# A change to a kernel

A Trainium2 kernel in Tile. Each change is traced through the code before it is run; then its result is given, and at the end why.

## The inputs

From the reference program:

~~~python
D_MODEL = 1024
BATCH = 1
SEQ = 512
DEPTH = 1
DEC_BATCH = 8
DEC_SEQ = 1
PAST_LEN = 2048
PAGE_SIZE = 128
RET_DK = 256
RET_HEADS = D_MODEL // RET_DK
RET_DV = 2 * RET_DK
RET_QK = RET_HEADS * RET_DK
RET_V = RET_HEADS * RET_DV
RET_CHUNK = 128
ROPE_BASE = 10000.0
ATT_GROUPS = ((128, 1), (512, 4), (2048, 16))
N_GROUPS = len(ATT_GROUPS)
ATT_HPG = 4
ATT_HD = 128
ATT_HEADS = N_GROUPS * ATT_HPG
ATT_W = ATT_HEADS * ATT_HD
ATT_OUT = ATT_HPG * ATT_HD
ATT_STREAM_WIN = 128
FFN_HIDDEN = -(-8 * D_MODEL // (3 * 256)) * 256
EPS = 1e-6
IN_WIDTHS = (RET_QK, RET_QK, RET_V, RET_V, ATT_W, ATT_W, ATT_W, D_MODEL, D_MODEL)
IN_TOTAL = sum(IN_WIDTHS)
IN_SPLIT_IDX = tuple(int(c) for c in np.cumsum(IN_WIDTHS)[:-1])
kernel_name = "retnet_longnet_gated_hybrid"
_drawn_inputs = setup_inputs
def setup_inputs(seed: int = 0) -> dict:
    key = jax.random.key(seed)
    ks = jax.random.split(key, 16)
    nrm = jax.random.normal
    f32 = jnp.float32
    return {
        "x_prompt": nrm(ks[0], (BATCH, SEQ, D_MODEL), f32),
        "x_sample": nrm(ks[1], (DEC_BATCH, DEC_SEQ, D_MODEL), f32),
        "state_ret": 0.1 * nrm(ks[2], (DEPTH, DEC_BATCH, RET_HEADS, RET_DK, RET_DV), f32),
        "cache_kv_w128": nrm(ks[3], (DEPTH, DEC_BATCH, min(ATT_GROUPS[0][0], PAST_LEN), 2, ATT_HPG, ATT_HD), f32),
        "cache_kv_w512": nrm(ks[4], (DEPTH, DEC_BATCH, min(ATT_GROUPS[1][0], PAST_LEN), 2, ATT_HPG, ATT_HD), f32),
        "cache_kv_w2048": nrm(ks[5], (DEPTH, DEC_BATCH, min(ATT_GROUPS[2][0], PAST_LEN), 2, ATT_HPG, ATT_HD), f32),
        "ln1_g": 1.0 + 0.02 * nrm(ks[6], (DEPTH, D_MODEL), f32),
        "w_in": nrm(ks[7], (DEPTH, D_MODEL, IN_TOTAL), f32) * D_MODEL ** -0.5,
        "ret_gn_g": 1.0 + 0.02 * nrm(ks[8], (DEPTH, RET_V), f32),
        "w_pa": nrm(ks[9], (DEPTH, RET_V, D_MODEL), f32) * RET_V ** -0.5,
        "w_pb": nrm(ks[10], (DEPTH, ATT_OUT, D_MODEL), f32) * ATT_OUT ** -0.5,
        "w_o": nrm(ks[11], (DEPTH, D_MODEL, D_MODEL), f32) * D_MODEL ** -0.5,
        "ln2_g": 1.0 + 0.02 * nrm(ks[12], (DEPTH, D_MODEL), f32),
        "w_ffn_in": nrm(ks[13], (DEPTH, D_MODEL, 2 * FFN_HIDDEN), f32) * D_MODEL ** -0.5,
        "w_ffn_out": nrm(ks[14], (DEPTH, FFN_HIDDEN, D_MODEL), f32) * FFN_HIDDEN ** -0.5,
        "lnf_g": 1.0 + 0.02 * nrm(ks[15], (D_MODEL,), f32),
    }
def setup_inputs(seed=0):
    import zlib
    import numpy as np
    out = dict(_drawn_inputs(seed))
    spreads = {}
    factors = {'ret_gn_g': 8.0,
     'ln2_g': 4.059,
     'lnf_g': 8.016,
     'cache_kv_w128': 4.132,
     'cache_kv_w512': 4.227,
     'cache_kv_w2048': 4.32}
    for name, (base, spread) in spreads.items():
        noise = np.random.default_rng([zlib.crc32(name.encode()), seed]).standard_normal(out[name].shape)
        drawn = base * np.exp(spread * noise) if base else spread * noise
        out[name] = __import__('jax').numpy.asarray(drawn.astype(out[name].dtype))
    for name, factor in factors.items():
        out[name] = (out[name] * factor).astype(out[name].dtype)
    return out
~~~

## The kernel

This version passes the check below. Parts that the changes do not touch are left out, as marked.

~~~python
from collections import deque
from contextlib import ExitStack
import concourse.bass as bass
import concourse.tile as tile
from concourse import mybir
from concourse._compat import with_exitstack
F32 = mybir.dt.float32
F32R = mybir.dt.float32r
AF = mybir.ActivationFunctionType
ALU = mybir.AluOpType
AX = mybir.AxisListType
PSUM = bass.MemoryType.PSUM
DRAM = bass.MemoryType.DRAM
EPS = 1e-6
T, NS, C, D = 512, 8, 520, 1024
HF, HT = 260, 256
RH, DK, DV = 4, 256, 512
AH, HD = 4, 128
DILS = (1, 4, 16)
NFF = 22
NSUB = 194
GAMMA = [1.0 - 2.0 ** (-5.0 - h) for h in range(RH)]
# ... lines 23 to 28 left out
):
# ... lines 30 to 33 left out
    V, A, G_, PE, SP = nc.vector, nc.scalar, nc.gpsimd, nc.tensor, nc.sync
    cpool = ctx.enter_context(tc.tile_pool(name="cpool", bufs=1))
    wpool = ctx.enter_context(tc.tile_pool(name="wpool", bufs=3))
    bpool = ctx.enter_context(tc.tile_pool(name="bpool", bufs=1))
    dpool = ctx.enter_context(tc.tile_pool(name="dpool", bufs=1, space=DRAM))
    pmain = ctx.enter_context(tc.tile_pool(name="pmain", bufs=2, space=PSUM))
    pside = ctx.enter_context(tc.tile_pool(name="pside", bufs=3, space=PSUM))
    ctx.enter_context(tc.manual_schedule())
    def open_pool(name, side):
        return tc.alloc_tile_pool(name=name, bufs=1, side=side, reuse_waits="tile")
    def halves(ap):
        return ap.rearrange("p (f c) -> p f c", f=2)
    def tokv(ap):
        return halves(ap)[:, :, :HT]
    def smpv(ap):
        return halves(ap)[:, :, HT:HF]
    def tcol(t):
        return t + (4 if t >= HT else 0)
    def f32(ap):
        return ap.bitcast(F32)
    rp = open_pool("rp", "right")
    vec = cpool.tile([128, 40], F32, name="vec")
    warm = cpool.tile([128, 1], F32, name="warm")
# ... lines 57 to 59 left out
    om = rp.tile([128, NS, 32], F32, name="om")
    G_.memset(om, 0.0)
    G_.memset(om.rearrange("p b m -> p (b m)")[:, ::33], 1.0)
    xa = rp.tile([128, 4, C], F32, tag="g", name="xa")
    xb = [rp.tile([128, C], F32, tag="st", bufs=8, name=f"xb{i}") for i in range(4)]
    xraw = [xa[:, k, :] for k in range(4)] + xb
    cst = cpool.tile([128, 276], F32, name="cst")
# ... lines 67 to 75 left out
    delayed = []
    def later(n, fn):
        delayed.append([n, fn])
    def run_delayed(all_=False):
        for e in list(delayed):
            e[0] -= 1
            if all_ or e[0] <= 0:
                delayed.remove(e)
                e[1]()
    def step(name):
        q = tracks[name]
        while q:
            try:
                next(q[0])
                return
            except StopIteration:
                q.popleft()
    def pump():
        run_delayed()
        for name in pattern[tick[0] % len(pattern)]:
            step(name)
        tick[0] += 1
    def drain(name=None, all_=True):
        for nm in (name,) if name else ("P", "S"):
            while tracks[nm]:
                run_delayed()
                step(nm)
        if not name:
            run_delayed(True)
    def push(name, gen):
        tracks[name].append(gen)
        return gen
    def finish(name, gen):
        while gen in tracks[name]:
            run_delayed()
            step(name)
    raw, split = {}, {}
    NRAW = 4
    def load_sub(s):
        if s < NSUB:
            raw[s] = wpool.tile([128, 1024], F32, tag="raw", bufs=NRAW, name=f"raw{s}")
            SP.dma_start(raw[s], wall[s])
    def split_sub(s):
        if s >= NSUB or s in split:
            return
        r = raw.pop(s)
        h = wpool.tile([128, 1024], F32R, tag="wh", name=f"wh{s}")
        l = wpool.tile([128, 1024], F32R, tag="wl", name=f"wl{s}")
        A.activation(h, r, AF.Copy)
        split[s] = (h, l)
        def low():
            V.tensor_tensor(l, r, f32(h), op=ALU.subtract)
            load_sub(s + NRAW)
        later(2, low)
    tr = rp.tile([128, 2, C], F32, name="tr")
    for s in range(2):
        raw[s] = wpool.tile([128, 1024], F32, tag="raw", bufs=NRAW, name=f"raw{s}")
# ... lines 133 to 147 left out
    def product(pm, n, k, nk, src, fs):
        h, l = split[n // 8]
        j = n % 8
        wh, wl = h[:, j * 128:(j + 1) * 128], l[:, j * 128:(j + 1) * 128]
        xh, xl = src(k)
        for w, x, first, last in ((wh, xh, k == 0, False), (wh, xl, False, False), (wl, xh, False, k == nk - 1)):
            for f in fs:
                PE.matmul(pm[:, f, :HF], w, x[:, f * HF:(f + 1) * HF], start=first, stop=last)
    def unit(nk, src, evac=None):
        pm = pmain.tile([128, 2, 512], F32, tag="pm", name="pm")
        for k in range(nk):
            n = pos[0]
            pos[0] += 1
            if n % 8 == 0:
                for s in range(3):
                    split_sub(n // 8 + s)
            product(pm, n, k, nk, src, (0, 1))
            pump()
        if evac:
            evac(pm[:, :, :HF])
        return pm[:, :, :HF]
    def sbank(name="sp"):
        return pside.tile([128, 512], F32, tag="s", name=name)
    def abank(name="acc"):
        return pside.tile([128, 512], F32, tag="acc", bufs=1, name=name)
    def pe_T(out, in_, n=128):
        PE.transpose(out, in_, ident[:n, :n])
    BL = 65
    def rstd_rows(pool, ssq, rows, ncol, n, tag):
        v = pool.tile([128, 8], F32, tag=tag + "v", bufs=2, name="v")
        V.tensor_scalar(v[:rows, :ncol], ssq, 1.0 / n, EPS, op0=ALU.mult, op1=ALU.add)
        r = pool.tile([128, 8], F32, tag=tag + "r", bufs=2, name="r")
        G_.tensor_tensor(r[:rows, :ncol], v[:rows, :ncol], mhalf[:rows].to_broadcast([rows, ncol]), op=ALU.pow)
        return r
    def bcast_cols(out, r, rows, ncol):
        for j in range(ncol):
            PE.matmul(out[:, j, :], r[:rows, j:j + 1].to_broadcast([rows, 128]), ident[:rows, :rows],
                      start=True, stop=True)
    X0 = bpool.tile([128, 16, C], F32R, tag="bg", name="X0")
    X = bpool.tile([128, 16, C], F32R, tag="bx", name="X")
    def tmp(name="t"):
        return rp.tile([128, C], F32, tag="t", bufs=6, name=name)
    sp = sbank("warmup")
    for i in range(5):
        PE.matmul(sp[:, :256], om[:, :4, :].rearrange("p b m -> p (b m)"), om.rearrange("p b m -> p (b m)"), start=True,
                  stop=True)
    def x0_split(k):
        A.activation(X0[:, k, :], xraw[k], AF.Copy, scale=g1v[:, k:k + 1])
        V.scalar_tensor_tensor(X0[:, 8 + k, :], xraw[k], g1v[:, k:k + 1], f32(X0[:, k, :]), op0=ALU.mult,
                               op1=ALU.subtract)
    for s in range(2):
        split[s] = tuple(wpool.tile([128, 1024], F32R, tag=t, name=f"{t}{s}") for t in ("wh", "wl"))
    def w_split(s, i):
        q = slice(512 * i, 512 * i + 512)
        (h, l), r = split[s], raw[s]
        A.activation(h[:, q], r[:, q], AF.Copy)
        V.tensor_tensor(l[:, q], r[:, q], f32(h[:, q]), op=ALU.subtract)
    for i in range(2):
        if i:
# ... lines 207 to 216 left out
    rs1 = rp.tile([128, C], F32, tag="rs", name="rs1")
    sqa = rp.tile([128, 2, C], F32, tag="kth", name="sqa")
# ... lines 219 to 223 left out
    def gen_norm1():
        for _ in range(13):
# ... lines 226 to 229 left out
        for k in range(5, 8):
            sqs.append(tmp("sq"))
            A.activation(sqs[-1], xraw[k], AF.Square)
        yield
        for sq in sqs + [sqa[:, 0, :]]:
            V.tensor_tensor(ss, ss, sq, op=ALU.add)
        for _ in range(9):
            yield
        sp = sbank()
        for j in range(8):
            PE.matmul(sp[:BL, j:j + 1], ss[:, BL * j:BL * j + BL], ones1, start=True, stop=True)
        yield
        r = rstd_rows(rp, sp[:BL, :8], BL, 8, D, "n1")
        for _ in range(6):
            yield
        sps = (sbank(), sbank())
        for f in range(2):
            bcast_cols(sps[f][:, :HF].rearrange("p (j c) -> p j c", c=BL), r[:, 4 * f:4 * f + 4], BL, 4)
        yield
        for f in range(2):
            V.tensor_copy(rs1[:, f * HF:(f + 1) * HF], sps[f][:, :HF])
    def norm_rot(tens, which):
        for t, rv in ((tens[which], tokv(rs1)), (tens[which + "s"], smpv(rs1))):
            for i in range(2):
                G_.tensor_tensor(halves(t[:, i, :]), halves(t[:, i, :]), rv, op=ALU.mult)
    def gen_xnorm():
        def parts(k, xn):
            A.activation(X[:, k, :], xn, AF.Copy)
            later(2, lambda: V.tensor_tensor(X[:, 8 + k, :], xn, f32(X[:, k, :]), op=ALU.subtract))
        last = None
        for k in range(9):
            if k < 8:
                xn = tmp("xn")
                A.activation(xn, xraw[k], AF.Copy, scale=g1v[:, k:k + 1])
                G_.tensor_tensor(xn, xn, rs1, op=ALU.mult)
                yield
            if k:
                parts(k - 1, last)
                yield
            last = xn
    def x0src(k):
        return X0[:, k, :], X0[:, 8 + k, :]
    def xsrc(k):
        return X[:, k, :], X[:, 8 + k, :]
    SCO = (0, 512, 896, 1152)
    scs = [rp.tile([128, 1408], F32R, name=f"sc{i}") for i in range(2)]
    for i in range(2):
        G_.memset(f32(scs[i][:, 1152:1280]), 0.0)
    rd = [dpool.tile([1, T], F32, name=f"rd{h}") for h in range(RH)]
    vd = [dpool.tile([8, DV], F32, name=f"vd{h}") for h in range(RH)]
    for h in range(RH):
        Dt = rp.tile([128, T], F32, tag="Dt", bufs=1, name="Dt")
        A.dma_start(Dt, dmat[:, h, :])
        tens = {}
        def rot(which):
            st = {}
            cosv, sinv = halves(tr[:, 0, :]), halves(tr[:, 1, :])
            def ev0(pm):
                a, b = tmp("ra"), tmp("rb")
                V.tensor_tensor(halves(a), pm, cosv, op=ALU.mult)
                V.tensor_tensor(halves(b), pm, sinv, op=ALU.mult)
                st["a"], st["b"] = a, b
            def ev1(pm):
                a, b = st["a"], st["b"]
                full = rp.tile([128, 2, T], F32, tag=which + "T", name=which + "T")
                smp = rp.tile([128, 2, NS], F32, tag=which + "s", bufs=2, name=which + "s")
                c = tmp("rc")
                V.tensor_tensor(halves(c), pm, sinv, op=ALU.mult)
                d = tmp("rd")
                V.tensor_tensor(halves(d), pm, cosv, op=ALU.mult)
                for i, (u, w, op) in enumerate(((a, c, ALU.subtract), (b, d, ALU.add))):
                    V.tensor_tensor(halves(full[:, i, :]), tokv(u), tokv(w), op=op)
                    V.tensor_tensor(halves(smp[:, i, :]), smpv(u), smpv(w), op=op)
                if which == "k":
                    V.tensor_scalar(smp, smp, DK ** -0.5, None, op0=ALU.mult)
                tens[which], tens[which + "s"] = full, smp
            return ev0, ev1
        def gen_scores(h, tens, Dt):
            kt = [rp.tile([128, 4, DK], F32R, tag="kt" + i, name="kt" + i) for i in "hl"]
            tens["kt"] = kt
            q, k = tens["q"], tens["k"]
            for _ in range(3 if h else 8):
                yield
            for jb in range(4):
                n = T - 128 * jb
                sp = sbank()
                for dt in range(2):
                    PE.matmul(sp[:, :n], k[:, dt, jb * 128:(jb + 1) * 128], q[:, dt, jb * 128:], start=dt == 0,
                              stop=dt == 1)
                yield
                t = tmp("sc")
                o = SCO[jb] + (128 if jb == 3 else 0)
                hi, lo = scs[0][:, o:o + n], scs[1][:, o:o + n]
                V.tensor_tensor(t[:, :n], sp[:, :n], Dt[:, :n], op=ALU.mult)
                A.activation(hi, t[:, :n], AF.Copy)
                later(2, lambda hi=hi, lo=lo, t=t, n=n: V.tensor_tensor(lo, t[:, :n], f32(hi), op=ALU.subtract))
            for jp in range(2):
                sp = sbank()
                for i in range(2):
                    for dt in range(2):
                        jb = 2 * jp + i
                        pe_T(sp[:, i * 256 + dt * 128:i * 256 + dt * 128 + 128], k[:, dt, jb * 128:(jb + 1) * 128])
                yield
                for i in range(2):
                    jb = 2 * jp + i
                    A.activation(kt[0][:, jb, :], sp[:, i * 256:(i + 1) * 256], AF.Copy, scale=kdec[:, h, jb:jb + 1])
                yield
                for i in range(2):
                    jb = 2 * jp + i
                    V.scalar_tensor_tensor(kt[1][:, jb, :], sp[:, i * 256:(i + 1) * 256], kdec[:, h, jb:jb + 1],
                                           f32(kt[0][:, jb, :]), op0=ALU.mult, op1=ALU.subtract)
        def gen_vT(h, c, vT, tens):
            yield
            sp = sbank()
            for jb in range(4):
                pe_T(sp[:, jb * 128:(jb + 1) * 128], vT[:, tcol(128 * jb):tcol(128 * jb) + 128])
            yield
            spv = sp.rearrange("p (j c) -> p j c", j=4)
            hi, lo = (v[:, :, c * 128:(c + 1) * 128] for v in tens["v"])
            A.activation(hi, spv, AF.Copy)
            yield
            V.tensor_tensor(lo, spv, f32(hi), op=ALU.subtract)
        def gen_out(h, tens):
            v, kt = tens["v"], tens["kt"]
            three = ((0, 0), (0, 1), (1, 0))
            acc = rp.tile([128, T], F32, tag="rs", name="ssa")
            for c in range(4):
                sp = sbank()
                for jb in range(4):
                    i0 = min(jb * 128, HT)
                    for x, y in three:
                        PE.matmul(sp[:, i0:], v[x][:, jb, c * 128:(c + 1) * 128], scs[y][:, SCO[jb]:SCO[jb] + T - i0],
                                  start=jb == 0 and x == y, stop=jb == 3 and x == 1)
                    if jb == 0:
                        yield
                yield
                A.activation(tokv(GT[:, 4 * h + c, :]), halves(sp), AF.Copy)
                if c == 0:
                    A.activation(acc, sp, AF.Square)
                else:
                    sq = tmp("sq")
                    A.activation(sq[:, :T], sp, AF.Square)
                    later(2, lambda sq=sq: G_.tensor_tensor(acc, acc, sq[:, :T], op=ALU.add))
            for dt in range(2):
                sp = sbank()
                for jb in range(4):
                    for x, y in three:
                        PE.matmul(sp, kt[x][:, jb, dt * 128:(dt + 1) * 128], v[y][:, jb, :], start=jb == 0 and x == y,
                                  stop=jb == 3 and x == 1)
                    if jb % 2:
                        yield
                sf = tmp("sf")
                A.activation(sf[:, :DV], sp, AF.Copy)
                yield
                later(2, lambda sf=sf, dt=dt: SP.dma_start(s_p[0, 0, h, dt * 128:(dt + 1) * 128, :], sf[:, :DV]))
            sp = sbank()
            for j in range(4):
                PE.matmul(sp[:, j:j + 1], acc[:, j * 128:(j + 1) * 128], ones1, start=True, stop=True)
            yield
            r = rstd_rows(rp, sp[:, :4], 128, 4, DV, "gn")
            rs = rp.tile([128, T], F32, tag="rs", name="rs")
            yield
            SP.dma_start(rd[h].rearrange("o (j p) -> p (o j)", p=128), r[:, :4])
            SP.dma_start(rs, rd[h].to_broadcast([128, T]))
            for _ in range(4):
                yield
            for c in range(4):
                o = tokv(GT[:, 4 * h + c, :])
                V.scalar_tensor_tensor(o, o, gnv[:, 4 * h + c:4 * h + c + 1], halves(rs), op0=ALU.mult, op1=ALU.mult)
                yield
                G_.tensor_tensor(o, o, tokv(tens["g"][:, c, :]), op=ALU.mult)
                yield
        def gen_sample(h, tens):
            qs, ks, vs = tens["qs"], tens["ks"], tens["vs"]
            sp = sbank()
            for c in range(4):
                pe_T(sp[:NS, c * 128:(c + 1) * 128], vs[:, c, :])
            yield
            vrow = tmp("vrow")
            V.tensor_copy(vrow[:NS, :DV], sp[:NS, :])
            vbs, sts = {}, {}
            def load_state(i):
                if i < 2 * NS:
                    sts[i] = rp.tile([128, DV], F32, tag="st", bufs=8, name="st")
                    SP.dma_start(sts[i], state[0, i // 2, h, i % 2 * 128:i % 2 * 128 + 128, :])
            def load_v(b):
                if b < NS:
                    vbs[b] = rp.tile([128, DV], F32, tag="vb", bufs=2, name="vb")
                    SP.dma_start(vbs[b], vd[h][b:b + 1, :].to_broadcast([128, DV]))
            kvs = {}
            def outer(i):
                if i < 2 * NS:
                    b, dt = divmod(i, 2)
                    kvs[i] = tmp("kv")
                    A.activation(kvs[i][:, :DV], vbs[b], AF.Copy, scale=ks[:, dt, b:b + 1])
            ys = {}
            def store(i):
                SP.dma_start(s_s[0, i // 2, h, i % 2 * 128:i % 2 * 128 + 128, :], sts[i])
                later(6, lambda: load_state(i + 8))
            def first(i):
                b = i // 2
                ys[b] = rp.tile([128, DV], F32, tag="y", bufs=4, name="y")
                A.activation(ys[b], sts[i], AF.Copy, scale=qs[:, 0, b:b + 1])
                later(2, lambda: store(i))
            def second(i):
                b = i // 2
                V.scalar_tensor_tensor(ys[b], sts[i], qs[:, 1, b:b + 1], ys[b], op0=ALU.mult, op1=ALU.add)
                later(2, lambda: store(i))
            for i in range(2):
                load_state(i)
            yield
            SP.dma_start(vd[h], vrow[:NS, :DV])
            load_v(0)
            load_v(1)
            for i in range(2, 8):
                load_state(i)
            acc = abank("oacc")
            for _ in range(6):
                yield
            outer(0)
            yield
            for i in range(2 * NS):
                b, dt = divmod(i, 2)
                outer(i + 1)
                V.scalar_tensor_tensor(sts[i], sts[i], GAMMA[h], kvs.pop(i)[:, :DV], op0=ALU.mult, op1=ALU.add)
                if dt:
                    load_v(b + 2)
                later(1, lambda i=i, f=second if dt else first: f(i))
                yield
                if i % 8 == 7:
                    yield
                    yield
                    for bb in range(b - 3, b + 1):
                        j = bb % 4
                        PE.matmul(acc[32 * j:32 * j + 32, :], om[:, bb, :], ys[bb], start=b == 3, stop=b == NS - 1,
                                  tile_position=(0, 32 * j), skip_group_check=True)
                    yield
            oa = tmp("oa")
            V.tensor_copy(oa[:, :DV], acc)
            yield
            sp = sbank()
            for c in range(4):
                PE.matmul(sp[:, c * 8:(c + 1) * 8], oa[:, c * 128:(c + 1) * 128], bones[:, :NS], start=True, stop=True)
            yield
            os_ = rp.tile([128, 2, 32], F32, tag="os", name="os")
            V.tensor_copy(os_[:, 0, :], sp[:, :32])
            V.tensor_tensor(os_[:, 1, :], os_[:, 0, :], os_[:, 0, :], op=ALU.mult)
            yield
            sp = sbank()
            PE.matmul(sp[:, :32], ones1.to_broadcast([128, 128]), os_[:, 1, :], start=True, stop=True)
            yield
            ss = rp.tile([128, NS], F32, tag="ss", bufs=1, name="ss")
            V.tensor_reduce(ss, sp[:, :32].rearrange("p (c b) -> p b c", c=4), AX.X, ALU.add)
            r = rstd_rows(rp, ss, 128, NS, DV, "gs")
            yield
            yield
            for c in range(4):
                o = os_[:, 0, c * 8:(c + 1) * 8]
                V.scalar_tensor_tensor(o, o, gnv[:, 4 * h + c:4 * h + c + 1], r, op0=ALU.mult, op1=ALU.mult)
                V.tensor_tensor(smpv(GT[:, 4 * h + c, :]), o.rearrange("p (f b) -> p f b", f=2),
                                tens["gs"][:, c, :].rearrange("p (f b) -> p f b", f=2), op=ALU.mult)
                if c % 2:
                    yield
        src = x0src if h == 0 else xsrc
        for which in ("q", "k"):
            e0, e1 = rot(which)
            if h == 0 and which == "q":
                pattern[:] = ["P"]
                push("P", gen_norm1())
                pms = [pmain.tile([128, 2, 512], F32, tag="pm", name="pm") for _ in range(2)]
                for u, k in [(u, k) for k in range(4) for u in range(2)] + [(u, k) for u in range(2) for k in range(4, 8)]:
                    product(pms[u], 8 * u + k, k, 8, src, (0, 1))
                    if u and k == 4:
                        split_sub(2)
                    pump()
                    if k == 7:
                        (e0, e1)[u](pms[u][:, :, :HF])
                pos[0] = 16
            elif h == 0:
                unit(8, src, e0)
                p1 = unit(8, src)
                drain("P")
                e1(p1)
                norm_rot(tens, "q")
                norm_rot(tens, "k")
                push("S", gen_xnorm())
                pattern[:] = ["P", "S"]
            else:
                unit(8, src, e0)
                unit(8, src, e1)
        push("P", gen_scores(h, tens, Dt))
        tens["v"] = [rp.tile([128, 4, DV], F32R, tag="v" + i, bufs=1, name="v" + i) for i in "hl"]
        tens["vs"] = rp.tile([128, 4, NS], F32, tag="vs", bufs=2, name="vs")
        for c in range(4):
            def ev_v(pm, c=c):
                vT = tmp("vT")
                if h == 0:
                    V.tensor_tensor(halves(vT), pm, halves(rs1), op=ALU.mult)
                    V.tensor_copy(halves(tens["vs"][:, c, :]), smpv(vT))
                else:
                    A.activation(halves(vT), pm, AF.Copy)
                    V.tensor_copy(halves(tens["vs"][:, c, :]), pm[:, :, HT:HF])
                push("P", gen_vT(h, c, vT, tens))
            unit(8, src, ev_v)
        if h:
            finish("P", go)
        else:
            drain("S")
        if h == 0:
            GT = bpool.tile([128, 16, C], F32, tag="bg", name="GT")
        go = push("P", gen_out(h, tens))
        if h:
            finish("S", gs)
        gs = push("S", gen_sample(h, tens))
        tens["g"] = rp.tile([128, 4, C], F32, tag="g", bufs=1, name="g")
        tens["gs"] = rp.tile([128, 4, NS], F32, tag="gs", bufs=2, name="gs")
        for c in range(4):
            def ev_g(pm, c=c, tens=tens):
                g = tens["g"][:, c, :]
                A.activation(halves(g), pm, AF.Silu)
                later(1, lambda: V.tensor_copy(halves(tens["gs"][:, c, :]), smpv(g)))
            unit(8, xsrc, ev_g)
    sgp = [None, None]
    SG = {}
    GC = ((0, 1, 2), (3, 4, 5, 6, 7))
    def open_gates(i):
        sgp[i] = open_pool(f"sg{i}", "left")
        n = len(GC[i])
        t = sgp[i].tile([128, 2 * n, C], F32, name=f"SG{i}")
        for j, c in enumerate(GC[i]):
            SG[0, c], SG[1, c] = t[:, j, :], t[:, n + j, :]
    def gate(c, w):
        def ev_gate(pm, s=SG[w, c]):
            A.activation(halves(s), pm, AF.Tanh, scale=0.5)
            later(1, lambda: V.tensor_scalar(s, s, 0.5, 0.5, op0=ALU.mult, op1=ALU.add))
        unit(8, xsrc, ev_gate)
    open_gates(0)
    for c in GC[0]:
        for w in range(2):
            gate(c, w)
    drain()
    rp.release()
    olp = open_pool("olp", "left")
    OT = olp.tile([128, 2, AH, C], F32R, name="OT")
    sT = olp.tile([128, 3, 3, 128], F32, name="sT")
    V.memset(sT, 0.0)
    srow = olp.tile([128, 3, 2, 128], F32, name="srow")
    ap = open_pool("ap", "right")
    amk = ap.tile([128, 512], F32, name="amk")
    SP.dma_start(amk, amask)
    mask0 = amk[:, 0:256]
    masks = (None, amk[:, 256:384], amk[:, 384:512])
    d0 = [dpool.tile([T, 2], F32, name=f"d0{h}") for h in range(AH)]
    cd = [dpool.tile([1, 3 * T], F32, name=f"cd{h}") for h in range(AH)]
    qd = [dpool.tile([128, 128], F32, name=f"qd{g}") for g in range(3)]
    def gen_att(g, h, got, head):
        qT, kT, vT = got[0], got[1], got[2]
        vtok = ap.tile([128, 4, HD], F32, tag="vtok", bufs=2, name="vtok")
        ktok = ap.tile([128, 4, HD], F32, tag="ktok", bufs=2, name="ktok")
        stt = head["st0"] if g == 0 else head["st12"]
        o = 2 * (g - 1) if g else 0
        S = ap.tile([128, 4, 256 if g == 0 else 128], F32, tag=f"S{min(g, 1)}", bufs=1 if g == 0 else 2, name="S")
        ng = ap.tile([128, 4], F32, tag="ng", bufs=2, name="ng")
        yield
        yield
        if g == 0:
            for bp in range(2):
                sp = sbank()
                for i in range(2):
                    b = 2 * bp + i
                    lo = 128 if b == 0 else 0
                    PE.matmul(sp[:, i * 256 + lo:(i + 1) * 256], qT[:, b * 128:(b + 1) * 128],
                              kT[:, (b - 1) * 128 + lo:(b + 1) * 128], start=True, stop=True)
                yield
                for i in range(2):
                    b = 2 * bp + i
                    lo = 128 if b == 0 else 0
                    V.tensor_tensor_reduce(S[:, b, lo:], sp[:, i * 256 + lo:(i + 1) * 256], mask0[:, lo:], 1.0, -3e38,
                                           op0=ALU.add, op1=ALU.max, accum_out=stt[:, b, o:o + 1])
        else:
            sp = sbank()
            for b in range(4):
                PE.matmul(sp[:, b * 128:(b + 1) * 128], qT[:, b * 128:(b + 1) * 128], kT[:, b * 128:(b + 1) * 128],
                          start=True, stop=True)
            yield
# ... lines 615 to 618 left out
        for b in range(4):
            lo = 128 if g == 0 and b == 0 else 0
            A.activation(S[:, b, lo:], S[:, b, lo:], AF.Exp, bias=ng[:, b:b + 1], accum_out=stt[:, b, o + 1:o + 2])
        if g == 0:
            yield
        sp = sbank()
        for b in range(4):
            pe_T(sp[:, b * 128:(b + 1) * 128], vT[:, b * 128:(b + 1) * 128])
        yield
        A.activation(vtok, sp.rearrange("p (j c) -> p j c", j=4), AF.Copy)
        blks = (3,) if g == 0 else range(4)
        sp = sbank()
# ... lines 631 to 633 left out
        b0 = blks[0]
        A.activation(ktok[:, b0:, :], sp[:, b0 * 128:].rearrange("p (j c) -> p j c", c=128), AF.Copy)
        def kvout():
            for which, t in ((0, ktok), (1, vtok)):
                if g == 0:
                    SP.dma_start(kvps[g][0, 0, :, which, h, :], t[:, 3, :])
                else:
                    SP.dma_start(kvps[g][0, 0, :, which, h, :].rearrange("(i r) d -> i r d", r=4), t)
        later(3, kvout)
        parts = [(b, 128) for b in range(4)] + [(b, 0) for b in range(1, 4)] if g == 0 else [(b, 0) for b in range(4)]
        where = {}
        for i0 in range(0, len(parts), 4):
            sp = sbank()
            pt = ap.tile([128, 512], F32, tag="pt", bufs=3, name="pt")
            part = parts[i0:i0 + 4]
            for i, (b, lo) in enumerate(part):
                pe_T(sp[:, i * 128:(i + 1) * 128], S[:, b, lo:lo + 128])
                where[b, lo] = pt[:, i * 128:(i + 1) * 128]
            yield
            n = 128 * len(part)
            V.tensor_copy(pt[:, :n], sp[:, :n])
        yield
        sp = sbank()
        for b in range(4):
            src = [(b, 0, b)] if g else [(b, 128, b)] + ([(b, 0, b - 1)] if b else [])
            for i, (bb, lo, kb) in enumerate(src):
                PE.matmul(sp[:, b * 128:(b + 1) * 128], vtok[:, kb, :], where[bb, lo], start=i == 0, stop=i == len(src) - 1)
        yield
        A.activation(head["O"][:, g, :], sp, AF.Copy)
    def gen_combine(h, head, after):
        while after in tracks["P"]:
            yield
        st0, st12, O = head["st0"], head["st12"], head["O"]
        m0 = ap.tile([128, 4, 2], F32, tag="m0", name="m0")
# ... lines 668 to 670 left out
        for _ in range(4):
# ... lines 672 to 674 left out
        M = ap.tile([128, 4, 1], F32, tag="M", name="M")
        V.tensor_tensor(M, ms[0], ms[1], op=ALU.max)
        V.tensor_tensor(M, M, ms[2], op=ALU.max)
        E = ap.tile([128, 3, 4, 1], F32, tag="E", name="E")
        for g in range(3):
            V.tensor_tensor(E[:, g], ms[g], M, op=ALU.subtract)
        A.activation(E, E, AF.Exp)
        yield
        W = ap.tile([128, 3, 4, 1], F32, tag="W", name="W")
# ... lines 684 to 691 left out
        cb = ap.tile([128, 3, T], F32, tag="cb", name="cb")
        SP.dma_start(cd[h].rearrange("o (g p r) -> p (o g) r", g=3, r=4), E.rearrange("p g r o -> p g (r o)"))
        SP.dma_start(cb.rearrange("p g t -> p (g t)"), cd[h].to_broadcast([128, 3 * T]))
        for _ in range(4):
            yield
        def mod4(t):
            return t.rearrange("p (i r) -> p r i", r=4)
        def res(t):
            return t.rearrange("p (r i) -> p r i", r=4)
# ... lines 701 to 709 left out
        yield
        A.activation(tokv(OT[:, 0, h, :]), halves(t), AF.Copy)
        yield
        V.tensor_tensor(tokv(OT[:, 1, h, :]), halves(t), tokv(f32(OT[:, 0, h, :])), op=ALU.subtract)
        yield
    def gen_srow(g):
        sp = sbank()
# ... lines 717 to 719 left out
        qr = ap.tile([128, 128], F32, tag="qr", bufs=2, name="qr")
        A.activation(qr, sp[:, :128], AF.Copy)
        A.activation(srow[:, g].rearrange("p i c -> p (i c)"), sp[:, 128:384], AF.Copy)
        def out():
            SP.dma_start(qd[g], qr)
            for h in range(AH):
                SP.dma_start(kvss[g][0, :, 0, :, h, :], srow[32 * h:32 * h + 8, g])
        later(3, out)
        yield
    for h in range(AH):
        head = {"st0": ap.tile([128, 4, 2], F32, tag="st0", bufs=2, name="st0"),
                "st12": ap.tile([128, 4, 4], F32, tag="st12", bufs=2, name="st12"),
                "O": ap.tile([128, 3, T], F32, tag="O", bufs=2, name="O")}
        for g in range(3):
            got = {}
            def ev(pm, i, scale, g=g, h=h, got=got):
                t = ap.tile([128, T], F32, tag="qkv"[i] + "T", bufs=2, name="qkv"[i] + "T")
                if g == 0:
                    A.activation(halves(t), pm[:, :, :HT], AF.Copy, scale=scale)
                else:
                    A.activation(t.rearrange("p (r f i) -> p r f i", r=4, f=2),
                                 pm[:, :, :HT].rearrange("p f (i r) -> p r f i", r=4), AF.Copy, scale=scale)
                V.tensor_scalar(sT[:, g, i, 32 * h:32 * h + 8].rearrange("p (f c) -> p f c", f=2), pm[:, :, HT:HF], scale,
                                None, op0=ALU.mult)
                got[i] = t
            for i in range(3):
                unit(8, xsrc, lambda pm, i=i: ev(pm, i, HD ** -0.5 if i == 0 else 1.0))
            ga = push("P", gen_att(g, h, got, head))
        finish("S", gc) if h else None
# ... lines 749 to 758 left out
    GA = glp.tile([128, 16, C], F32R, name="GA")
    GS = {}
    def gsplit(k, t, i):
        GS[k] = (t[:, i, :], t[:, i + 1, :])
        A.activation(GS[k][0], GT[:, k, :], AF.Copy)
        later(1, lambda: V.tensor_tensor(GS[k][1], GT[:, k, :], f32(GS[k][0]), op=ALU.subtract))
    def gen_gsplit():
        for k in range(8):
            gsplit(k, GA, 2 * k)
            yield
# ... lines 769 to 772 left out
    def gen_satt(sa):
        Pm = sa.tile([128, 3, 1024], F32, name="Pm")
        G_.memset(Pm, 0.0)
        S = sa.tile([128, 3, 128], F32, name="Ss")
        G_.memset(S, 0.0)
        work = [(g, b) for g in range(3) for b in range(0, NS, 2)]
        area = bpool.tile([128, 16 * C], F32, tag="bg", name="area")
        def kvbuf(i, n=4):
            return area[:, i % n * 1024:i % n * 1024 + 1024].rearrange("p (u c) -> p u c", u=2)
        def qbuf(i):
            return area[:, 4096 + i % 3 * 1024:4096 + i % 3 * 1024 + 1024].rearrange("p (u c) -> p u c", u=2)
        pr = area[:, 7168:8192].rearrange("p (u c) -> p u c", u=2)
        def loadkv(i, which):
            if i < len(work):
                g, b = work[i]
                src = caches[g][0, b:b + 2, :, which, :, :].rearrange("b (j d) h e -> d j b (h e)", d=DILS[g])[0]
                SP.dma_start(kvbuf(i, 7 if which else 4), src)
        def loadq(i):
            if i < len(work):
                g, b = work[i]
                for u in range(2):
                    src = bass.AP(tensor=qd[g].tensor, offset=qd[g].offset + (b + u) * 128,
                                  ap=[[0, 128], [32 * 128, 4], [1, 128]])
                    SP.dma_start(qbuf(i)[:, u, :].rearrange("p (h e) -> p h e", h=4), src)
# ... lines 797 to 799 left out
        for _ in range(4):
            yield
        for i, (g, b) in enumerate(work):
            for u in range(2):
                for h in range(AH):
# ... lines 805 to 811 left out
        ps = sa.tile([128, 3, 128], F32, name="ps")
# ... lines 813 to 816 left out
        for _ in range(3):
            yield
        sp = sbank()
        for g in range(3):
            pe_T(sp[:, g * 128:(g + 1) * 128], S[:, g, :])
        for g in range(3):
            PE.matmul(sp[:, 384 + g:385 + g], ps[:, g, :], ones1, start=True, stop=True)
        yield
        mx = sa.tile([128, 4], F32, name="mx")
        V.tensor_reduce(mx[:, 0:1], sp[:, :387], AX.X, ALU.max, negate=True)
        Pr = sa.tile([128, 388], F32, name="Pr")
# ... lines 828 to 830 left out
        for _ in range(3):
            yield
        sp = sbank()
# ... lines 834 to 839 left out
        for _ in range(3):
            yield
        acc = abank("sacc")
        for i, (g, b) in enumerate(work):
            vt = kvbuf(i, 7)
            for u in range(2):
                for h in range(AH):
                    PE.matmul(acc[32 * h:32 * h + 32, :128], Pm[:, g, (b + u) * 128 + h * 32:(b + u) * 128 + h * 32 + 32],
                              vt[:, u, h * 128:(h + 1) * 128], start=i == 0 and u == 0,
                              stop=i == len(work) - 1 and u == 1, tile_position=(0, 32 * h), skip_group_check=True)
            yield
            loadkv(i + 7, 1)
        o = sa.tile([128, 128], F32, name="so")
# ... lines 853 to 857 left out
        sp = sbank()
# ... lines 859 to 861 left out
        for f in range(2):
            hi = OT[:, 0, :, f * HF + HT:(f + 1) * HF]
            A.activation(hi, sv[:, :, 4 * f:4 * f + 4], AF.Copy)
            V.tensor_tensor(OT[:, 1, :, f * HF + HT:(f + 1) * HF], sv[:, :, 4 * f:4 * f + 4], f32(hi), op=ALU.subtract)
        yield
    GB = bpool.tile([128, 16, C], F32R, tag="bx", name="GB")
# ... lines 868 to 872 left out
    for c in range(8):
        def ev_a(pm, c=c):
            s = halves(SG[0, c])
            V.tensor_tensor(s, s, pm, op=ALU.mult)
        if c == 6:
            pattern[:] = ["S", "S", ""]
        unit(16, lambda k: GS[k], ev_a)
    drain()
    M = bpool.tile([128, 16, C], F32R, tag="bg", name="M")
    for c in range(8):
        def ev_b(pm, c=c):
            s = halves(SG[1, c])
            V.tensor_tensor(s, s, pm, op=ALU.mult)
            G_.tensor_tensor(SG[0, c], SG[0, c], SG[1, c], op=ALU.add)
            later(3, lambda: A.activation(M[:, c, :], SG[0, c], AF.Copy))
            later(6, lambda: V.tensor_tensor(M[:, 8 + c, :], SG[0, c], f32(M[:, c, :]), op=ALU.subtract))
        unit(4, lambda k: (OT[:, 0, k, :], OT[:, 1, k, :]), ev_b)
    glp.release()
    sgp[1].release()
# ... lines 892 to 894 left out
    hT = hp.tile([128, 8, C], F32, name="hT")
    rs2 = hp.tile([128, C], F32, name="rs2")
    fp = open_pool("fp", "right")
    X2 = bpool.tile([128, 16, C], F32R, tag="bx", name="X2")
    acc2 = fp.tile([128, C], F32, name="acc2")
    xres = {}
    def ftmp(name):
        return fp.tile([128, C], F32, tag="t", bufs=6, name=name)
    def load_x(c):
        if c < 8:
            xres[c] = fp.tile([128, C], F32, tag="xr", bufs=2, name="xr")
            SP.dma_start(xres[c], xT[:, c, :])
    load_x(0)
    load_x(1)
    for c in range(8):
        def ev_o(pm, c=c):
# ... lines 911 to 913 left out
            V.tensor_scalar(x2, h, g2v[:, c:c + 1], None, op0=ALU.mult)
            A.activation(X2[:, c, :], x2, AF.Copy)
            later(2, lambda: V.tensor_tensor(X2[:, 8 + c, :], x2, f32(X2[:, c, :]), op=ALU.subtract))
            if c == 0:
                A.activation(acc2, h, AF.Square)
            else:
                sq = ftmp("sq2")
                A.activation(sq, h, AF.Square)
                later(3, lambda: V.tensor_tensor(acc2, acc2, sq, op=ALU.add))
            load_x(c + 2)
        unit(8, lambda k: (M[:, k, :], M[:, 8 + k, :]), ev_o)
    def gen_norm2():
        for _ in range(8):
            yield
        sp = sbank()
        for j in range(8):
            PE.matmul(sp[:BL, j:j + 1], acc2[:, BL * j:BL * j + BL], ones1, start=True, stop=True)
        yield
        r = rstd_rows(fp, sp[:BL, :8], BL, 8, D, "n2")
# ... lines 933 to 942 left out
    U = [None] * (2 * NFF)
    UA = bpool.tile([128, 16, C], F32R, tag="bg", name="UA")
    UB = fp.tile([128, 28, C], F32R, name="UB")
    for i in range(2 * NFF):
        U[i] = UA[:, i, :] if i < 16 else UB[:, i - 16, :]
    for i in range(NFF):
        s = {}
        def ev_fa(pm, s=s):
            t = ftmp("fa")
            V.tensor_tensor(halves(t), pm, halves(rs2), op=ALU.mult)
            A.activation(t, t, AF.Silu)
            s["a"] = t
        def ev_fb(pm, i=i, s=s):
            t = ftmp("fb")
            V.tensor_tensor(halves(t), pm, halves(rs2), op=ALU.mult)
            V.tensor_tensor(t, t, s["a"], op=ALU.mult)
            A.activation(U[i], t, AF.Copy)
            later(2, lambda: V.tensor_tensor(U[NFF + i], t, f32(U[i]), op=ALU.subtract))
        pa = unit(8, lambda k: (X2[:, k, :], X2[:, 8 + k, :]), ev_fa if i else None)
        pb = unit(8, lambda k: (X2[:, k, :], X2[:, 8 + k, :]), ev_fb if i else None)
        if i == 0:
            drain("P")
            ev_fa(pa)
            ev_fb(pb)
    yt = bpool.tile([128, 4, D], F32, tag="bx", name="yt")
    ys = fp.tile([4, 2, D], F32, name="ys")
    gb = fp.tile([128, D], F32, name="gb")
    SP.dma_start(gb, lnf.to_broadcast([128, D]))
    ssp = fp.tile([128, 4, 8], F32, name="ssp")
    sss = fp.tile([4, 2, 8], F32, name="sss")
    def fin_T(c, f):
        h = hT[:, c, :]
        sp, sp2 = sbank(), sbank()
        for j in range(2):
            o = f * HF + 128 * j
            pe_T(sp[:, j * 128:(j + 1) * 128], h[:, o:o + 128])
        pe_T(sp2[:4, :128], h[:, f * HF + HT:(f + 1) * HF])
        return sp, sp2
    def fin_sq(c, f, sp, sp2):
        for j in range(2):
            junk = ftmp("junk")
            A.activation(junk[:, :128], sp[:, j * 128:(j + 1) * 128], AF.Square, accum_out=ssp[:, 2 * f + j, c:c + 1])
        junk = ftmp("junk")
        A.activation(junk[:4, :128], sp2[:4, :128], AF.Square, accum_out=sss[:, f, c:c + 1])
    def fin_g(c, f, sp, sp2):
        cs = slice(c * 128, (c + 1) * 128)
        V.tensor_tensor(yt[:, 2 * f:2 * f + 2, cs], sp[:, :256].rearrange("p (j c) -> p j c", j=2),
                        gb[:, cs][:, None, :].to_broadcast([128, 2, 128]), op=ALU.mult)
        V.tensor_tensor(ys[:, f, cs], sp2[:4, :128], gb[:4, cs], op=ALU.mult)
    def gen_final(c):
        for _ in range(5):
# ... lines 994 to 1004 left out
    def fin_out(f, sp, sp2):
        fin_sq(7, f, sp, sp2)
        s = fp.tile([128, 4], F32, tag="fs", bufs=2, name="fs")
# ... lines 1008 to 1012 left out
        for i in range(2):
            cs = slice(512 * i, 512 * i + 512)
            for j in (2 * f, 2 * f + 1):
                if j % 2:
                    A.activation(yt[:, j, cs], yt[:, j, cs], AF.Copy, scale=r[:, 1:2])
                else:
                    V.tensor_scalar(yt[:, j, cs], yt[:, j, cs], r[:, 0:1], None, op0=ALU.mult)
# ... lines 1020 to 1022 left out
    def usrc(k):
        return U[k], U[NFF + k]
    def ev_f(pm, c, f=None):
        fs = slice(None) if f is None else slice(f, f + 1)
        h = halves(hT[:, c, :])[:, fs]
        V.tensor_tensor(h, pm[:, fs], h, op=ALU.add)
    pattern[:] = ["P"]
    for c in range(7):
        unit(NFF, usrc, lambda pm, c=c: ev_f(pm, c))
        push("P", gen_final(c))
    base = pos[0]
    for s in range(base // 8, NSUB):
        split_sub(s)
    for f in range(2):
        pm = pmain.tile([128, 2, 512], F32, tag="pm", name="pm")
# ... lines 1038 to 1050 left out
_OUTS = [(1, 512, 1024), (8, 1, 1024), (1, 1, 4, 256, 512), (1, 8, 4, 256, 512),
         (1, 1, 128, 2, 4, 128), (1, 8, 1, 2, 4, 128), (1, 1, 512, 2, 4, 128), (1, 8, 1, 2, 4, 128),
         (1, 1, 512, 2, 4, 128), (1, 8, 1, 2, 4, 128)]
def _constants(np):
    t = np.arange(T)
    pos = np.concatenate([t[:HT], np.full(4, 2048), t[HT:], np.full(4, 2048)]).astype(np.float32)
    half = DK // 2
    inv = np.power(np.float32(10000.0), -np.arange(half, dtype=np.float32) / np.float32(half)).astype(np.float32)
    ang = (pos[None, :] * inv[:, None]).astype(np.float32).astype(np.float64)
# ... lines 1060 to 1063 left out
    for h in range(RH):
        diff = t[None, :] - p[:, None]
        dmat[:, h] = np.where(diff >= 0, GAMMA[h] ** np.maximum(diff, 0), 0.0) * DK ** -0.5
        for j in range(4):
            kdec[:, h, j] = GAMMA[h] ** (T - 1 - (128 * j + p)) * DK ** -0.5
    neg = -1e30
    jj = np.arange(256)
# ... lines 1071 to 1078 left out
def _tiles(w):
    k, n = w.shape
    return w.reshape(k // 128, 128, n // 128, 128).transpose(2, 0, 1, 3)
def _layout(np, i):
# ... lines 1083 to 1101 left out
    xp, xs = f["x_prompt"][0], f["x_sample"][:, 0]
    x = np.concatenate([xp[:HT], xs[:4], xp[HT:], xs[4:]])
    xT = np.ascontiguousarray(x.reshape(C, 8, 128).transpose(2, 1, 0))
    vecs = np.ascontiguousarray(np.concatenate([f["ln1_g"][0].reshape(8, 128).T, f["ln2_g"][0].reshape(8, 128).T,
# ... lines 1106 to 1110 left out
def kernel(**inputs):
    import numpy as np
    import concourse.bacc as bacc
    from concourse.bass_utils import run_bass_kernel_spmd
    arrays = _layout(np, inputs)
    nc = bacc.Bacc("TRN2", target_bir_lowering=False, num_devices=1, dynamic_dma_scratch_size=1024)
    args = [nc.dram_tensor(n, a.shape, mybir.dt.from_np(a.dtype), kind="ExternalInput").ap() for n, a in arrays.items()]
    args += [nc.dram_tensor(f"out{i}", s, F32, kind="ExternalOutput").ap() for i, s in enumerate(_OUTS)]
    with tile.TileContext(nc) as tc:
        tile_hybrid_layer(tc, *args)
    r = run_bass_kernel_spmd(nc, [arrays], core_ids=[0])
    return tuple(r.results[0][f"out{i}"] for i in range(len(_OUTS)))
~~~

## The check

Each version is built for the chip and then run in the instruction-level simulator with its race detector on. The run must end, and the outputs must be finite and agree with the reference within bounds. A version can fail by a data race, a semaphore race, a deadlock, NaN or inf, wrong values, a read of memory that it has not written, or a refusal by the build. The simulator fills memory that was never written with NaN and refuses most reads of bytes that still belong to an earlier tile. Tile gives a tile its slot at its first write; tiles of one tag take their slots in the order in which the code first writes them, while other ready work may be reordered; a deadlock over slots is found when the kernel is built.

## Change 1, to the kernel above

~~~diff
--- before.py
+++ after.py
@@ -308,21 +308,34 @@
             kt = [rp.tile([128, 4, DK], F32R, tag="kt" + i, name="kt" + i) for i in "hl"]
             tens["kt"] = kt
             q, k = tens["q"], tens["k"]
-            for _ in range(3 if h else 8):
+            parts = []
+            for x, i in ((q, "h"), (k, "l")):
+                p = rp.tile([128, 4, T], F32R, tag="v" + i, bufs=1, name="p" + i)
+                hi, lo = p[:, 0:2, :], p[:, 2:4, :]
+                A.activation(hi, x, AF.Copy)
+                later(3, lambda x=x, hi=hi, lo=lo: V.tensor_tensor(lo, x, f32(hi), op=ALU.subtract))
+                parts.append((hi, lo))
+                yield
+            (qh, ql), (kh, kl) = parts
+            for _ in range(4 if h else 8):
                 yield
             for jb in range(4):
                 n = T - 128 * jb
                 sp = sbank()
-                for dt in range(2):
-                    PE.matmul(sp[:, :n], k[:, dt, jb * 128:(jb + 1) * 128], q[:, dt, jb * 128:], start=dt == 0,
-                              stop=dt == 1)
-                yield
+                i0 = min(jb * 128, HT)
+                mm = [(dt, x, y) for dt in range(2) for x, y in ((kh, qh), (kh, ql), (kl, qh))]
+                for i, (dt, x, y) in enumerate(mm):
+                    PE.matmul(sp[:, :T - i0], x[:, dt, jb * 128:(jb + 1) * 128], y[:, dt, i0:], start=i == 0,
+                              stop=i == len(mm) - 1)
+                yield
+                sp = sp[:, jb * 128 - i0:]
                 t = tmp("sc")
                 o = SCO[jb] + (128 if jb == 3 else 0)
                 hi, lo = scs[0][:, o:o + n], scs[1][:, o:o + n]
                 V.tensor_tensor(t[:, :n], sp[:, :n], Dt[:, :n], op=ALU.mult)
                 A.activation(hi, t[:, :n], AF.Copy)
                 later(2, lambda hi=hi, lo=lo, t=t, n=n: V.tensor_tensor(lo, t[:, :n], f32(hi), op=ALU.subtract))
+            tens["v"] = [rp.tile([128, 4, DV], F32R, tag="v" + i, bufs=1, name="v" + i) for i in "hl"]
             for jp in range(2):
                 sp = sbank()
                 for i in range(2):
@@ -518,7 +531,6 @@
                 unit(8, src, e0)
                 unit(8, src, e1)
         push("P", gen_scores(h, tens, Dt))
-        tens["v"] = [rp.tile([128, 4, DV], F32R, tag="v" + i, bufs=1, name="v" + i) for i in "hl"]
         tens["vs"] = rp.tile([128, 4, NS], F32, tag="vs", bufs=2, name="vs")
         for c in range(4):
             def ev_v(pm, c=c):
~~~

### Trace

1. The hunks in order.
 - Hunk 1a (`gen_scores`): the opening wait becomes two steps that build `p` tiles `[128, 4, T]` F32R under tags `vh` (from q) and `vl` (from k), bufs=1. Each takes an ACT copy and a VectorE subtract through `later(3)`. Then come 4 yields (8 for h = 0).
 - Hunk 1b: each score block becomes six F32R matmuls over query columns from `i0`, and `sp` is re-sliced.
 - Hunk 1c: `tens["v"]` is created after the `jb` loop.
 - Hunk 2: the old creation of `tens["v"]` before the v units goes away.

2. Shapes. q and k are `full`, `[128, 2, 512]` F32. `p[:, 0:2, :]` and `p[:, 2:4, :]` are the same shape. A `p` tile is 4·512·4 = 8192 bytes per partition, and a v tile `[128, 4, DV]` with DV = 512 is also 8192. The tag does not grow. ACT writes `hi` from F32 and VectorE writes `lo` as F32R, both SBUF to SBUF, with one starting partition. Matmul operands are F32R on both sides.

3. Block indices. jb=0: i0 = 0, width 512, slice offset 0, n = 512. jb=1: i0 = 128, width 384, offset 0, n = 384. jb=2: i0 = 256, width 256, offset 0. jb=3: i0 = min(384, 256) = 256, width 256, offset 384−256 = 128, n = 128. For jb=3, `sp[:, :n]` after the slice is bank columns 128..255, which are queries 384..511. These are the columns that `Dt[:, :128]` expects. Each output is at most 512 fp32, one bank.

4. Accumulation. `mm` has 6 entries. `start` is set only at i = 0 and `stop` at i = 5. All six name the same columns, so the first matmul clears the bank's bits and the rest add, as the Trainium skill's page on PSUM describes `first_mm`. No other group is open in that bank.

5. Are the low parts emitted before a matmul reads them? k's ACT copy is in generator step 2 with `later(3)`, so the subtract appears at the third `run_delayed`. For h ≥ 1 steps 3 to 6 are the four yields, and the first matmul is in step 7. Even in `finish`, where each step follows one `run_delayed`, five calls pass. For h = 0 there are more. Readers follow writers.

6. Does `p` overwrite a v that is still wanted? Track P is a FIFO: `push("P", gen_scores(...))` stands behind `gen_out(h-1)`. All matmuls on v(h−1) are emitted before `gen_scores(h)` takes its first step. The first write of `p` needs only readers already emitted. v(h) is first written in `gen_vT`, after `gen_scores(h)` has ended, and the last readers of `p` (the jb=3 matmuls) come before. p and v are never needed together.

7. Who reads `tens["v"]` before it exists? `gen_vT` reads it after its transposes, and `gen_out` when first stepped. Both are queued behind `gen_scores` of the same `tens`. `ev_v` uses only `tens["vs"]`, set outside. The key exists in time.

8. Does the delay push reads past a rewrite of a single-slot tag? Count pumps from head 0's v units, P stepping on even and S on odd pumps. Scores now take 18 steps for h = 0 and 14 later (before 16 and 11); four `gen_vT` take 12, `gen_out` 28. Head 0's chain ends at step 58, so scores(1) starts at step 59, pump 116. Its last `Dt` read is at pump 136 and the next `Dt` load at 160. The k transposes end near 140; k is rewritten at 191 and q at 175. For head 2, `gen_out(1)` ends its yields at step 112 (pump 222), and `finish("P", go)` at 224 runs scores(2)'s first step. The last `Dt` read is at 242, before 256. These orders hold.

9. Tag `t` has 6 slots and `vT` tiles now wait longer. Head 0, pump 24: three vT, two xn, one sc, six in all. Head 1, pump 132: four vT, `vrow`, one sc, six. Its transposes fall at pumps 146, 152, 158 and 164, before `ev0` at 167.

10. Head 2, pump 242: four vT, kv0 (written at 241), and the last sc (freed by its `later(2)` at 244). At 243 `outer(i + 1)` writes kv1 before the `scalar_tensor_tensor` that reads kv0. That asks for a seventh tile. Head 3 meets it at 337 to 339, also after a `finish`. Is this a cycle? kv1's write is on ACT. kv0's reader is on VectorE and needs kv0, already written by ACT, and `sts[0]`, whose load is earlier on SP. The VectorE work before it (sc mult, earlier subtracts) depends on no ACT work behind kv1. So VectorE can consume kv0, its slot frees, and ACT goes on. It is a stall of one instruction on these lines. A builder that placed slots strictly in written order across engines would refuse it; the printed lines do not settle what `manual_schedule` does there.

11. `scs` is rewritten by scores(h) after `gen_out(h-1)` has emitted its matmuls, by the same FIFO. PSUM use stays one `sbank` per block, read in the next step. The matmuls of jb+1 take another of three slots.

12. Values. The score is now kh·qh + kh·ql + kl·qh. Only the product of the two low parts is dropped, as in `product` and `gen_out`. For h = 0 `norm_rot` rewrites q and k before `gen_scores` is pushed, so the split sees normalised data. k itself still feeds `kt` in full F32. The error should be on the scale of the other split products.

13. Weighing. Slot sharing, indices, accumulation and dictionary order close. The riskiest new access is kv1's write in heads 2 and 3 while six `t` tiles are held. It is closed by the kv0 reader `V.scalar_tensor_tensor(sts[i], sts[i], GAMMA[h], kvs.pop(i)...)`, which sits on another engine and does not wait for kv1. A pass is expected, with a slot deadlock as the main remaining risk.

Verdict before the run: it passes the check (chance of passing: 62 in 100).

### Result

The version passed the check.

## Why change 1 passed

A near version deadlocked:

~~~text
DeadlockException: Deadlock detected!
Tile g_2956 (needed by I-3043, InstActivation from kernel.py::563) is waiting for a slot of tag 'g' (without tag= or offset=, a tile's tag is its name) of pool 'rp' (bufs=1); all of that tag's slots are held by qg_2929.
Tile pm_3118 (needed by I-3122, InstMatmult from kernel.py::155) is waiting for a slot of tag 'pm' (without tag= or offset=, a tile's tag is its name) of pool 'pmain' (bufs=2); all of that tag's slots are held by pm_2958, pm_3044.
[cut]
~~~

From that version to this one (the hunks that bear on the fault; 2 others are left out):

~~~diff
--- before.py
+++ after.py
@@ -306,23 +306,23 @@
             return ev0, ev1
         def gen_scores(h, tens, Dt):
+            kt = [rp.tile([128, 4, DK], F32R, tag="kt" + i, name="kt" + i) for i in "hl"]
+            tens["kt"] = kt
             q, k = tens["q"], tens["k"]
-            if h:
-                qg = rp.tile([128, 4, C], F32R, tag="g", bufs=1, name="qg")
-                q3 = (qg[:, 0:2, :T], qg[:, 2:4, :T])
-                k3 = [rp.tile([128, 2, T], F32R, tag="kt" + i, name="k" + i) for i in "hl"]
-                for x, (hi, lo) in ((q, q3), (k, k3)):
-                    A.activation(hi, x, AF.Copy)
-                    later(3, lambda x=x, hi=hi, lo=lo: V.tensor_tensor(lo, x, f32(hi), op=ALU.subtract))
-                    yield
-                ops = [(k3[0], q3[0]), (k3[0], q3[1]), (k3[1], q3[0])]
-            else:
-                ops = [(k, q)]
-            for _ in range(6):
+            parts = []
+            for x, i in ((q, "h"), (k, "l")):
+                p = rp.tile([128, 4, T], F32R, tag="v" + i, bufs=1, name="p" + i)
+                hi, lo = p[:, 0:2, :], p[:, 2:4, :]
+                A.activation(hi, x, AF.Copy)
+                later(3, lambda x=x, hi=hi, lo=lo: V.tensor_tensor(lo, x, f32(hi), op=ALU.subtract))
+                parts.append((hi, lo))
+                yield
+            (qh, ql), (kh, kl) = parts
+            for _ in range(4 if h else 8):
                 yield
             for jb in range(4):
                 n = T - 128 * jb
                 sp = sbank()
-                i0 = min(jb * 128, HT) if h else jb * 128
-                mm = [(dt, x, y) for dt in range(2) for x, y in ops]
+                i0 = min(jb * 128, HT)
+                mm = [(dt, x, y) for dt in range(2) for x, y in ((kh, qh), (kh, ql), (kl, qh))]
                 for i, (dt, x, y) in enumerate(mm):
                     PE.matmul(sp[:, :T - i0], x[:, dt, jb * 128:(jb + 1) * 128], y[:, dt, i0:], start=i == 0,
~~~

The change could most easily have broken at the single slot of tags `vh` and `vl`, through `p = rp.tile([128, 4, T], F32R, tag="v" + i, bufs=1, name="p" + i)`. The next user of those slots is `tens["v"]`, first written in `gen_vT`. `push("P", gen_vT(h, c, vT, tens))` queues it behind `gen_scores` on the same FIFO track, so every matmul reading `p` is emitted before v is written. The old v is safe too, because `gen_out(h-1)` stands ahead on that track.

The near version put the query split in `qg`, tag `g`. The next user there is `tens["g"]`, written by `A.activation(halves(g), pm, AF.Silu)` from the main unit loop, which does not wait for `gen_scores(h)` on track P. A recount puts head 2's first such write after pump 231, but its first score matmul at pump 236 (likely this head; the message names none). The Silu waits for `qg`'s slot and the two `pm` tiles wait to be evacuated. The unit matmul I-3122 waits for `pm`, and likely the score matmuls that would free `qg` stand behind it on TensorE. The rule comes from the code's emission order and the message's slot holders.

On a chip. No chip run of this version is shown, and a pass in the simulator leaves that open.

The trace in hindsight. The forecast was right. Step 6 decided it: track P puts old v readers, `p` and new v in one order. Recounted: 18, 14, 12 and 28 steps, scores(1) at pump 116, scores(2) started by the `finish` at 224, the last `Dt` read at 242, and six `t` tiles with kv1 as a seventh at 243 all agree. The pass settles step 10's doubt about how slots are placed: that request builds without a deadlock. Step 13 ranked it above the single-slot tags, where the near version failed, though step 6 had closed those. Step 10 rested partly on unknown builder behaviour; no deciding step rested on left-out lines.

To carry over. When scratch data borrows a bufs=1 tag, find who emits the tag's next first write: it is safe if that writer is queued behind the scratch's last reader on the same generator track. It can deadlock if the main loop writes it before those readers are emitted and a later matmul needs that write's evacuation.
